# A change to a kernel

A Trainium2 kernel in raw Bass. Each change is traced through the code before it is run; then its result is given, and at the end why.

## The inputs

From the reference program:

~~~python
D_MODEL = 1024
BATCH = 1
SEQ = 256
DEPTH = 2
N_MIXERS = 2
SB_HEADS = 16
SB_HEAD_DIM = D_MODEL // SB_HEADS
SB_BLOCK = 128
RET_HEADS = 4
RET_QK_DIM = D_MODEL // RET_HEADS
RET_V_DIM = 2 * D_MODEL // RET_HEADS
RET_CHUNK = 128
ROPE_BASE = 10000.0
MLP_HIDDEN = 4 * D_MODEL
RMS_EPS = 1e-6
GN_EPS = 1e-6
N_SB_LAYERS = (DEPTH + N_MIXERS - 1) // N_MIXERS
N_RET_LAYERS = DEPTH // N_MIXERS
F32 = jnp.float32
N_A_LAYERS = DEPTH // 2
N_B_LAYERS = DEPTH - N_A_LAYERS
EPS = 1e-6
NEG_INF = -1e30
ROPE_THETA = 10000.0
GLA_HEADS = 4
GLA_DK = D_MODEL // (2 * GLA_HEADS)
GLA_DV = D_MODEL // GLA_HEADS
GLA_GATE_RANK = 16
GLA_TAU = 16.0
GLA_CHUNK = 64
GLA_IN = 2 * GLA_HEADS * GLA_DK + 2 * GLA_HEADS * GLA_DV + GLA_GATE_RANK
NSA_HEADS = 16
NSA_KV_HEADS = 4
NSA_GROUP = NSA_HEADS // NSA_KV_HEADS
NSA_HEAD_DIM = D_MODEL // NSA_HEADS
CMP_BLOCK = 32
CMP_STRIDE = 16
CMP_HIDDEN = 4 * NSA_HEAD_DIM
SEL_BLOCK = 64
SEL_TOPK = 16
WINDOW = 512
NSA_QCHUNK = 32
FFN_DIM = 2816
def setup_inputs(seed=0):
    out = dict(first_inputs(seed))
    for name, value in second_inputs(seed + 1).items():
        if name != "x":
            out[name + "_2"] = value
    return out
def setup_inputs(seed=0):
    import zlib
    import numpy as np
    out = dict(_drawn_inputs(seed))
    spreads = {}
    factors = {'norm_ffn_2': 3.129,
     'gla_norm_2': 4.837,
     'kv_norm_2': 8.0,
     'cmp_pe_k_2': 64.0,
     'cmp_pe_v_2': 64.0,
     'ffn_conv_b_2': 3.095,
     'norm_final_2': 8.678}
    for name, (base, spread) in spreads.items():
        noise = np.random.default_rng([zlib.crc32(name.encode()), seed]).standard_normal(out[name].shape)
        drawn = base * np.exp(spread * noise) if base else spread * noise
        out[name] = __import__('jax').numpy.asarray(drawn.astype(out[name].dtype))
    for name, factor in factors.items():
        out[name] = (out[name] * factor).astype(out[name].dtype)
    return out
~~~

## The kernel

This version passes the check below. Parts that the changes do not touch are left out, as marked.

~~~python
import numpy as np
import concourse.bass as bass
from concourse import mybir
F32 = mybir.dt.float32
F32R = mybir.dt.float32r
I32 = mybir.dt.int32
ALU = mybir.AluOpType
ACT = mybir.ActivationFunctionType
AX = mybir.AxisListType
T = 256
D = 1024
P = 128
TT = T // P
KT = D // P
PIECE = 2048
RING = 3
EPS = 1e-6
NEG = -1e30
SB_HEADS, RET_HEADS, GLA_HEADS, NSA_HEADS, NSA_KV = 16, 4, 4, 16, 4
# ... lines 20 to 22 left out
CMP = 16
# ... lines 24 to 27 left out
S_BALPHA = S_CONV + 2 * FFN_TILES * 8
S_W2K = S_BALPHA + 4
S_W2V = S_W2K + 2 * P
S_PE = S_W2V + 2 * 64
S_ALPHA = S_PE + 2 * 16
S_ID = S_ALPHA + 512
S_TOTAL = S_ID + P
N_LOW = KT * 16
N_GATE = KT * 48
N_TOTAL = N_LOW + N_GATE + 80
TAB = 1100
# ... lines 39 to 41 left out
C_RCOS, C_RSIN, C_SWAP, C_CAUSAL = 0, T, 2 * T, 2 * T + P
C_CADD = C_CAUSAL + 384
C_CMUL = C_CADD + TT * CMP
C_BD = C_CMUL + TT * CMP
# ... lines 46 to 51 left out
G_NSA = 161
G_END = 212
ARENA = 17408
def build(nc, ws, small, narrow, tables, decay, rows, x_in, out):
    from contextlib import ExitStack
    ctx = ExitStack()
    with ctx:
        def sb(name, shape, dt=F32):
            return ctx.enter_context(nc.sbuf_tensor(name, shape, dt))
        def sem(name):
            return ctx.enter_context(nc.semaphore(name))
# ... lines 63 to 65 left out
        x_hi, x_lo = sb("x_hi", [P, KT, T], F32R), sb("x_lo", [P, KT, T], F32R)
        y_hi, y_lo = sb("y_hi", [P, 12, T], F32R), sb("y_lo", [P, 12, T], F32R)
        n_hi, n_lo = sb("n_hi", [P, N_TOTAL], F32R), sb("n_lo", [P, N_TOTAL], F32R)
        sm = sb("sm", [P, S_TOTAL])
        tab = sb("tab", [P, TAB])
# ... lines 71 to 73 left out
        arena = sb("arena", [P, ARENA])
        ps = ctx.enter_context(nc.psum_tensor("ps", [P, 8, 512], F32))
        ident = sm[:, S_ID:S_ID + P]
# ... lines 77 to 80 left out
        def region(at, *dims):
            n = int(np.prod(dims))
            assert at + n <= ARENA, (at, n)
            v = arena[:, at:at + n]
            if len(dims) == 2:
                v = v.rearrange("p (a b) -> p a b", b=dims[1])
            if len(dims) == 3:
                v = v.rearrange("p (a b c) -> p a b c", b=dims[1], c=dims[2])
            return v
# ... lines 90 to 103 left out
        gl_v, gl_r = region(2048, TT, D), region(4096, TT, D)
        gl_c, gl_x, gl_l = region(6144, 4, T), region(7168, 4, T), region(8192, 4, T)
        gl_w = [region(9216 + 1024 * j, 4, T) for j in range(8)]
        gl_a = [region(8192, 4, P), region(8192 + 512, 4, P)]
        def gl_level(v, j):
            return v.rearrange("p a t -> p (a t)").rearrange("p (b n) -> p b n", n=2 << j)
        gl_across = gl_x[:, 0:2, :].rearrange("p a (b c) -> p (a b) c", c=P)
        gl_low = gl_l[0:16, 0, :]
        ns_raw = region(2048, 2, NSA_KV, T)
# ... lines 113 to 120 stand in the diff
        ns_l = region(7208, 2, 2, 2)
        ns_f = region(7216, 2, 2, 2)
        ns_cm, ns_cl = region(7232, TT, 16), region(7264, TT, 16)
        ns_vbd = region(7296, 2, 8, 64)
        ns_kd = region(8320, 2, NSA_KV, T)
        ns_v = region(10368, TT, 512)
        ns_q, ns_qr = region(11392, KT, T), region(13440, KT, T)
        ns_k, ns_t1 = region(15488, 2, 2, T), region(4608, 2, 2, T)
        ns_p = region(15488, 2, 2, 384)
        ns_cs, ns_cp = region(2048, TT, 16, CMP), region(2560, 4, P)
        ns_pre, ns_gt = region(7296, 2, T), region(7808, T)
        ns_xh = y_hi[:, 0:8, :].rearrange("p a t -> p (a t)")[:, 0:1920].rearrange("p (i l n) -> p i l n", i=2, n=60)
        ns_xl = y_lo[:, 0:8, :].rearrange("p a t -> p (a t)")[:, 0:1920].rearrange("p (i l n) -> p i l n", i=2, n=60)
        ns_xhf, ns_xlf = (y[:, 0:8, :].rearrange("p a t -> p (a t)") for y in (y_hi, y_lo))
        loaded = sem("small_loaded")
        x_loaded = [sem(f"x_loaded{t}") for t in range(TT)]
        half_done = sem("first_token_tile_done")
        tab_in, row_in = sem("tables_loaded"), sem("row_loaded")
        weights_in = [sem(f"weights_in{s}") for s in range(RING)]
        hi_ready, lo_ready = sem("piece_hi"), sem("piece_lo")
        done = sem("piece_done")
        n_ready = sem("narrow_split")
        ss_ready, ms_ready, rstd_ready = sem("sumsq_ready"), sem("meansq_ready"), sem("rstd_ready")
        xs_ready, xt_done = sem("xs_ready"), sem("norm_transposed")
        xT_hi, xT_lo = sem("xT_hi"), sem("xT_lo")
        h_ready = sem("h_ready")
        pow_ready = sem("power_ready")
        act_step, dve_step = sem("act_step"), sem("dve_step")
        stored = sem("stored")
        class Evac:
            def __init__(self, name):
                self.freed = sem(name + "_unit_freed")
        def bank(u):
            return 4 + u % 3
# ... lines 155 to 185 left out
        sb_u, rt_u, gl_u, ns_u = Evac("sb"), Evac("ret"), Evac("gla"), Evac("nsa")
        sbz, sbc, sbe, sbl, sbm = sem("sb_z"), sem("sb_clipped"), sem("sb_exp"), sem("sb_log"), sem("sb_softplus")
        sbs, sbt, sbx, sba, sbo, sbv = (sem("sb_masked"), sem("sb_summed"), sem("sb_weights"), sem("sb_wmasked"),
                                        sem("sb_out"), sem("sb_out_copied"))
        mlp_s = [(sem(f"mlp{i}_freed"), sem(f"mlp{i}_hidden"), sem(f"mlp{i}_hi"), sem(f"mlp{i}_square")) for i in range(2)]
        y_h = sem("sb_out_hi")
        ffn_s = [(sem(f"ffn{i}_freed"), sem(f"ffn{i}_hidden"), sem(f"ffn{i}_base"), sem(f"ffn{i}_tap"),
                  sem(f"ffn{i}_silu"), sem(f"ffn{i}_product"), sem(f"ffn{i}_hi")) for i in range(2)]
        rt_qk, rt_sc, rt_dec, rt_o, rt_of, rt_ms, rt_rs, rt_yr, rt_tr, rt_ya, rt_yd = (
            sem("ret_qk"), sem("ret_scores"), sem("ret_decayed"), sem("ret_o"), sem("ret_o_free"),
            sem("ret_var"), sem("ret_rstd"), sem("ret_y"), sem("ret_transposed"), sem("ret_yT_hi"), sem("ret_yT_lo"))
        gl_pj, gl_x_r, gl_e, gl_lg, gl_df, gl_ex, gl_wr, gl_lv, gl_cp, gl_o, gl_s, gl_m, gl_p, gl_yr, gl_tr, gl_ya, gl_yd, gl_rg = (
            sem("gla_small_proj"), sem("gla_logit"), sem("gla_exp"), sem("gla_log"), sem("gla_diff"), sem("gla_decay"),
            sem("gla_w"), sem("gla_level"), sem("gla_level_copied"), sem("gla_o"), sem("gla_sumsq"), sem("gla_meansq"),
# ... lines 200 to 206 stand in the diff
            sem("nsa_tanh"), sem("nsa_gelu"), sem("nsa_cmp_kv"), sem("nsa_kc"), sem("nsa_vbd"), sem("nsa_roped"))
        ns_kdr, ns_cq, ns_ci, ns_ce, ns_cpr, ns_ct, ns_cc = (
            sem("nsa_kd"), sem("nsa_cmp_scores"), sem("nsa_cmp_shifted"), sem("nsa_cmp_exp"), sem("nsa_cmp_p"),
            sem("nsa_cmp_pT"), sem("nsa_cmp_pT_copied"))
        ns_qk, ns_add, ns_mx, ns_ex, ns_co, ns_pr, ns_tp, ns_tc, ns_o, ns_oa, ns_od = (
            sem("nsa_scores"), sem("nsa_masked"), sem("nsa_max"), sem("nsa_exp"), sem("nsa_coef"), sem("nsa_p"),
            sem("nsa_pT"), sem("nsa_pT_copied"), sem("nsa_o"),
            sem("nsa_oT_hi"), sem("nsa_oT_lo"))
        block = ctx.enter_context(nc.Block())
        @block.sync
        def _(sp):
            for t in range(TT):
                sp.dma_start(h[:, t, :], x_in[t * P:(t + 1) * P, :]).then_inc(x_loaded[t], 16)
            def stream(g, turn=None):
                if turn is not None or g >= RING:
                    sp.wait_ge(lo_ready, plus(g - RING + 1, turn, RING))
                src = ws[g] if turn is None else ws[bass.ds(turn * RING + g, 1), :, :].rearrange("a p n -> p (a n)")
                sp.dma_start(ring[:, g % RING, :], src).then_inc(weights_in[g % RING], 16)
# ... lines 225 to 237 left out
        def _(pool):
# ... lines 239 to 263 left out
            for u in range(8):
                dst = rt_q if u < 4 else rt_k
# ... lines 266 to 269 left out
                gp.tensor_tensor(v[:, 1, :], b[:, 0:T], a[:, T:2 * T], ALU.add).then_inc(rt_qk, 1)
# ... lines 271 to 281 left out
            for j in range(8):
# ... lines 283 to 285 left out
                gp.tensor_tensor(w, w, k, ALU.mult).then_inc(gl_wk, 1)
            pool.wait_ge(row_in, 32)
            for t in range(TT):
                pool.wait_ge(gl_sl, t + 1)
                gp.tensor_tensor(gl_r[:, t, :], gl_r[:, t, :], rowg[:, :], ALU.mult).then_inc(gl_rg, 1)
# ... lines 291 to 295 left out
            def ffn(n):
                freed, ready, base, tap, sl, pr, hh = ffn_s[n]
                st = ffn_h[n]
                def up(c, turn):
                    for u in (2 * c, 2 * c + 1):
                        pool.wait_ge(sl, plus(u + 1, turn, 6))
                        gp.tensor_tensor(prod[:, u % 2, :], silu[:, u % 2, :], conv[:, u % 2, 1, :], ALU.mult)\
                          .then_inc(pr, 1)
                        pool.wait_ge(hh, plus(u + 1, turn, 6))
                        i = 4 * (c % 3) + u % 2
                        gp.tensor_tensor(y_lo[:, i, :], prod[:, u % 2, :], y_hi[:, i, :].bitcast(F32), ALU.subtract)\
                          .then_inc(ready, 1)
                st.run(pool, up, lambda c, turn: None)
            ffn(0)
            norm_power(7)
            pool.wait_ge(tab_in, 80)
# ... lines 312 to 318 stand in the diff
            for it in range(16):
                pool.wait_ge(ns_co, it + 1)
                for t in range(2):
                    v = ns_s[:, it % 3, :, P * t:P * t + P * (t + 1)]
                    f = ns_f[:, it % 2, :, t:t + 1].broadcast_to([P, 2, P * (t + 1)])
                    r = gp.tensor_tensor(v, v, f, ALU.mult)
# ... lines 325 to 329 left out
        def _(pe):
            mm = nc.tensor.matmul
# ... lines 332 to 340 left out
            def x_tiles(n, k):
                if k % 2 == 0:
                    pe.wait_ge(xT_lo, 4 * XT_OF[n] + k // 2 + 1)
            def split(g, turn=None, each=0):
                pe.wait_ge(lo_ready, plus(g + 1, turn, each))
            def mm3(o, lh, ll, rh, rl, start, stop):
                mm(o, lh, rh, start=start, stop=False, skip_group_check=True)
                mm(o, lh, rl, start=False, stop=False, skip_group_check=True)
                return mm(o, ll, rh, start=False, stop=stop, skip_group_check=True)
            def transposed(g, u, freed, first=None, turn=None, each=0, units=0):
                split(g, turn, each)
                if u >= 3:
                    pe.wait_ge(freed, plus(u - 2, turn, units))
                s = g % RING
                for j in range(2):
                    for k in range(KT):
                        if first is not None and j == 0:
                            x_tiles(first, k)
                        c = k * 256 + j * P
                        r = mm3(ps[:, bank(u), j * T:(j + 1) * T], w_hi[:, s, c:c + P], w_lo[:, s, c:c + P],
                                x_hi[:, k, :], x_lo[:, k, :], k == 0, k == KT - 1)
                r.then_inc(done, 1)
            def natural(g, u, freed):
                for e in range(2):
# ... lines 365 to 374 left out
                    r.then_inc(done, 1)
            def accumulate(g, tiles, first, last, turn=None, each=0):
# ... lines 377 to 385 left out
                r.then_inc(done, 1)
# ... lines 387 to 551 left out
            norm(6)
            hidden(6, ffn_h[0], ffn_s[0][0], ffn_s[0][1])
            norm(7)
            for u in range(4):
                transposed(G_NSA + u, u, ns_u.freed, first=7 if u == 0 else None)
# ... lines 557 to 633 stand in the diff
            def ns_qk_(it):
                br, pr = it // 8, it % 8
                if it == 0:
                    pe.wait_ge(ns_kdr, 2)
                    pe.wait_ge(ns_qrr, 4)
# ... lines 639 to 654 left out
            def ns_pv_(it):
                br, pr = it // 8, it % 8
                pe.wait_ge(ns_tc, it + 1)
                for i in range(2):
                    v = ns_v[:, :, br * 256 + (pr // 2) * 64:br * 256 + (pr // 2) * 64 + 64]
                    p_ = ns_p[:, it % 2, i, :]
                    o = ps[64 * i:64 * i + 64, pr // 2, (pr % 2) * T:(pr % 2 + 1) * T]
                    first = br == 0 and pr % 2 == 0
                    mm(o, v[:, 0, :], p_[:, 0:T], start=first, stop=False, skip_group_check=True)
                    r = mm(o[:, P:T], v[:, 1, :], p_[:, T:384], start=False, stop=br == 1, skip_group_check=True)
                return r
            ns_qk_(0)
            ns_qk_(1)
            for it in range(16):
                if it + 2 < 16:
# ... lines 670 to 679 stand in the diff
            for i in range(4):
                accumulate(G_NSA + 14 + i, (2 * i, 2 * i + 1), i == 0, i == 3)
            norm(8)
            hidden(8, ffn_h[1], ffn_s[1][0], ffn_s[1][1])
        @block.scalar
        def _(act):
            A = nc.scalar.activation
            steps = [0]
            act.dma_start(sm[:, :], small).then_inc(loaded, 16)
            act.dma_start(narrow_raw, narrow).then_inc(loaded, 16)
            act.dma_start(tab[:, :], tables[0]).then_inc(tab_in, 16)
            act.dma_start(rowg[:, :], rows[0:1, :].partition_broadcast(P)).then_inc(row_in, 16)
            def link(ins):
                steps[0] += 1
                ins.then_inc(act_step, 1)
                act.wait_ge(act_step, steps[0])
            def sumsq(n):
                for t in range(TT):
# ... lines 698 to 701 left out
                    A(xs[:, t, :], h[:, t, :], ACT.Square, accum_out=ssq[:, t:t + 1]).then_inc(ss_ready, 1)
            def hi(g, turn=None, each=0):
                s = g % RING
                act.wait_ge(weights_in[s], 16 * (g // RING + 1) + (0 if turn is None else turn * (16 * each // RING)))
                A(w_hi[:, s, :], ring[:, s, :], ACT.Copy).then_inc(hi_ready, 1)
            def refill(g, turn=None, each=0):
                if g + RING < G_END:
                    act.wait_ge(done, plus(g + 1, turn, each))
                    hi(g + RING, turn, each)
            def norm_tiles(n):
                i = XT_OF[n]
                for b in range(4):
                    act.wait_ge(xt_done, 4 * i + b + 1)
                    for k in (2 * b, 2 * b + 1):
                        c = S_GAIN + GAIN_OF[n] * KT + k
                        r = A(x_hi[:, k, :], ps[:, 4 + b, (k % 2) * T:(k % 2 + 1) * T], ACT.Copy, scale=sm[:, c:c + 1])
                    r.then_inc(xT_hi, 1)
# ... lines 719 to 722 left out
            def evac(u, g, dst, freed, func=ACT.Copy, scale=1.0, after=None):
                if after is not None:
                    act.wait_ge(freed, after)
                act.wait_ge(done, g + 1)
                A(dst, ps[:, bank(u), :], func, scale=scale).then_inc(freed, 1)
            def mlp(n):
                freed, ready, hh, sq = mlp_s[n]
                st = mlp_h[n]
                def up(c, turn):
                    for u in (2 * c, 2 * c + 1):
                        g = st.up(c) + u % 2
                        act.wait_ge(done, plus(g + 1, turn, st.each))
                        if u >= 2:
                            act.wait_ge(ready, plus(u - 1, turn, 6))
                        A(relu[:, u % 2, :], ps[:, bank(u), :], ACT.Relu).then_inc(freed, 1)
# ... lines 738 to 746 left out
            def ffn(n):
                freed, ready, base, tap, sl, pr, hh = ffn_s[n]
# ... lines 749 to 753 left out
                def up(c, turn):
                    for u in (2 * c, 2 * c + 1):
                        g = st.up(c) + u % 2
                        act.wait_ge(done, plus(g + 1, turn, st.each))
                        if u >= 2:
                            act.wait_ge(ready, plus(u - 1, turn, 6))
                        for e in range(2):
                            r = A(conv[:, u % 2, e, :], ps[:, bank(u), e * T:(e + 1) * T], ACT.Identity,
                                  scale=par(u, 4 + e, turn), bias=par(u, 6 + e, turn))
# ... lines 763 to 765 left out
                        A(silu[:, u % 2, :], conv[:, u % 2, 0, :], ACT.Silu).then_inc(sl, 1)
                        act.wait_ge(pr, plus(u + 1, turn, 6))
# ... lines 768 to 779 left out
            for u in range(8):
                if u == 4:
                    act.wait_ge(n_ready, 2)
                evac(u, G_SB + u, (sb_q if u < 4 else sb_k)[:, 2 * (u % 4):2 * (u % 4) + 2, :], sb_u.freed,
                     scale=0.125 if u < 4 else 1.0)
# ... lines 785 to 827 left out
            for i in range(8):
                act.wait_ge(rt_rs, i // 2 + 1)
                v = rt_g[:, i % 2, (i // 2) * 512:(i // 2 + 1) * 512]
                A(v, v, ACT.Copy, scale=rs8[:, i:i + 1]).then_inc(rt_yr, 1)
            for g in range(10):
                if g < 8:
                    act.wait_ge(rt_tr, g + 1)
                    if g >= 6:
                        act.wait_ge(done, G_RET + 24 + g - 6 + 1)
# ... lines 837 to 843 left out
            act.dma_start(tab[:, :], tables[2]).then_inc(tab_in, 16)
# ... lines 845 to 851 left out
            for u in range(1, 5):
                dst = (gl_q if u < 3 else gl_k)[:, 2 * ((u - 1) % 2):2 * ((u - 1) % 2) + 2, :]
# ... lines 854 to 856 left out
            A(gl_l[:, :, :], gl_l[:, :, :], ACT.Exp).then_inc(gl_e, 1)
            act.wait_ge(gl_e, 1)
            A(gl_l[:, :, :], gl_l[:, :, :], ACT.Ln, bias=1.0).then_inc(gl_lg, 1)
            refill(G_GLA + 4)
            for j in range(8):
# ... lines 862 to 864 left out
                A(w, w, ACT.Exp, scale=-1.0 / 16.0).then_inc(gl_ex, 1)
# ... lines 866 to 872 left out
            for t in range(TT):
                act.wait_ge(gl_u.freed, 15)
                A(gl_r[:, t, :], gl_r[:, t, :], ACT.Silu).then_inc(gl_sl, 1)
# ... lines 876 to 882 left out
            for g in range(4):
                act.wait_ge(gl_tr, g + 1)
                A(y_hi[:, 2 * g:2 * g + 2, :], ps[:, g, :].rearrange("p (a t) -> p a t", t=T), ACT.Copy).then_inc(gl_ya, 1)
# ... lines 886 to 889 left out
            act.dma_start(tab[:, :], tables[3]).then_inc(tab_in, 16)
# ... lines 891 to 894 left out
            for u in range(2):
                act.wait_ge(done, G_NSA + u + 1)
                for o in range(2):
                    src = ps[64 * o:64 * o + 64, bank(u), :].rearrange("p (a t) -> p a t", t=T)
                    A(ns_raw[0:64, u, o:o + 3:2, :], src, ACT.Copy)
                    r = A(ns_raw[64:128, u, o:o + 3:2, 0:T - 1], src[:, :, 1:T], ACT.Copy)
                r.then_inc(ns_u.freed, 1)
                refill(G_NSA + u)
            for u in range(2, 4):
                evac(u, G_NSA + u, ns_k[:, u - 2, :, :], ns_u.freed)
                refill(G_NSA + u)
# ... lines 906 to 943 stand in the diff
                    for t in range(2):
                        v = ns_s[:, it % 3, i, P * t:P * t + P * (t + 1)]
                        r = A(v, v, ACT.Exp, bias=ns_m[:, it % 2, i, t:t + 1], accum_out=ns_l[:, it % 2, i, t:t + 1])
                r.then_inc(ns_ex, 1)
            def ns_copy(it):
                act.wait_ge(ns_tp, it + 1)
                A(ns_p[:, it % 2, :, :], ps[:, 6:8, 0:384], ACT.Copy).then_inc(ns_tc, 1)
            ns_exp(0)
# ... lines 952 to 965 stand in the diff
                A(y_hi[:, 2 * g:2 * g + 2, :], ps[:, g, :].rearrange("p (a t) -> p a t", t=T), ACT.Copy)\
                    .then_inc(ns_oa, 1)
            for i in range(3):
                refill(G_NSA + 14 + i)
            norm(8, G_NSA + 17)
# ... lines 971 to 973 left out
        def _(dve):
            V = nc.vector
            steps, residuals = [0], [0]
            def link(ins):
                steps[0] += 1
                ins.then_inc(dve_step, 1)
                dve.wait_ge(dve_step, steps[0])
            def mean_square(n, t):
                dve.wait_ge(ss_ready, 2 * n + t + 1)
                V.tensor_scalar(msq[:, t:t + 1], ssq[:, t:t + 1], 1.0 / D, EPS, ALU.mult, ALU.add).then_inc(ms_ready, 1)
# ... lines 984 to 987 left out
            def refill(g, turn=None, each=0):
                if g + RING < G_END:
                    lo(g + RING, turn, each)
            def norm_tiles(n):
                i = XT_OF[n]
                for b in range(4):
                    dve.wait_ge(xT_hi, 4 * i + b + 1)
                    for k in (2 * b, 2 * b + 1):
                        c = S_GAIN + GAIN_OF[n] * KT + k
                        r = V.scalar_tensor_tensor(x_lo[:, k, :], ps[:, 4 + b, (k % 2) * T:(k % 2 + 1) * T],
                                                   sm[:, c:c + 1], x_hi[:, k, :].bitcast(F32), ALU.mult, ALU.subtract)
                    r.then_inc(xT_lo, 1)
            def scaled(n):
                for t in range(TT):
# ... lines 1002 to 1004 left out
                    V.tensor_scalar(xs[:, t, :], h[:, t, :], rstd[:, t:t + 1], None, ALU.mult).then_inc(xs_ready, 1)
# ... lines 1006 to 1013 left out
            def natural_norm(n, row, dst, ready):
                dve.wait_ge(row_in, 16 * (row + 1))
                for t in range(TT):
# ... lines 1017 to 1019 left out
                    V.scalar_tensor_tensor(dst[:, t, :], h[:, t, :], rstd[:, t:t + 1], rowg[:, :],
                                           ALU.mult, ALU.mult).then_inc(ready, 1)
            def residual(n, g):
                for j in range(4):
# ... lines 1024 to 1026 left out
                    if j == 2:
                        mean_square(n, 0)
                        dve.wait_ge(done, g + 1)
                    v = h[:, j // 2, (j % 2) * 512:(j % 2 + 1) * 512]
                    V.tensor_tensor(v, ps[:, j, :], v, ALU.add).then_inc(h_ready, 1)
            def mlp(n):
                freed, ready, hh, sq = mlp_s[n]
                st = mlp_h[n]
                def up(c, turn):
                    for u in (2 * c, 2 * c + 1):
                        dve.wait_ge(freed, plus(u + 1, turn, 6))
                        v = relu[:, u % 2, :]
                        V.tensor_tensor(square[:, u % 2, :], v, v, ALU.mult).then_inc(sq, 1)
# ... lines 1040 to 1050 left out
            def ffn(n):
                freed, ready, base, tap, sl, pr, hh = ffn_s[n]
# ... lines 1053 to 1121 left out
            for u in range(8):
# ... lines 1123 to 1125 left out
                src = ps[:, bank(u), :].rearrange("p (a t) -> p a t", t=T)
# ... lines 1127 to 1136 left out
            for i in range(8):
# ... lines 1138 to 1141 left out
                V.scalar_tensor_tensor(v, ps[:, i % 4, :], mv[:, i, 0:1], v, ALU.subtract, ALU.mult).then_inc(rt_of, 1)
                if i % 2 == 1:
                    V.tensor_scalar(ms8[:, i - 1:i + 1], mv[:, i - 1:i + 1, 1], EPS, None, ALU.add).then_inc(rt_ms, 1)
# ... lines 1145 to 1187 left out
            for j in range(8):
# ... lines 1189 to 1191 left out
                V.tensor_tensor(w, w, q, ALU.mult).then_inc(gl_wr, 1)
                if j < 5:
                    refill(G_GLA + 7 + j)
            dve.wait_ge(tab_in, 64)
# ... lines 1196 to 1218 left out
                dve.wait_ge(gl_ya, g + 1)
                y_pair(2 * g, g, gl_yd)
            for i in range(2):
                refill(G_GLA + 12 + i)
            residual(6, G_GLA + 15)
            norm(6, G_GLA + 14, G_GLA + 15)
# ... lines 1225 to 1234 stand in the diff
                    o = ns_x[:, i, l, :].rearrange("p (a n) -> p a n", n=15)
# ... lines 1236 to 1315 stand in the diff
                dve.wait_ge(ns_ce, 1)
                link(V.tensor_reduce(cl, c3, AX.X, ALU.add))
                link(V.reciprocal(cl, cl))
                link(V.tensor_tensor(ns_cl[:, :, :], ns_cl[:, :, :], ns_gate[:, :, 0:16], ALU.mult))
                for t in range(TT):
                    r = V.tensor_tensor(ns_cs[:, t, :, :], ns_cs[:, t, :, :], cmask(C_CMUL, t), ALU.mult)
                link(r)
                V.tensor_tensor(c3, c3, cl.unsqueeze(2).broadcast_to([P, 32, CMP]), ALU.mult).then_inc(ns_cpr, 1)
# ... lines 1324 to 1336 left out
            def ns_coef(it):
                dve.wait_ge(ns_ex, it + 1)
                l, f = ns_l[:, it % 2, :, :], ns_f[:, it % 2, :, :]
                link(V.reciprocal(f, l))
                br, pr = it // 8, it % 8
                g = ns_gate[:, :, 16 * (br + 1) + 2 * pr:16 * (br + 1) + 2 * pr + 2].rearrange("p t h -> p h t")
                V.tensor_tensor(f, f, g, ALU.mult).then_inc(ns_co, 1)
            ns_scores(0)
            ns_coef(0)
            ns_scores(1)
# ... lines 1347 to 1358 stand in the diff
            for i in range(2):
                refill(G_NSA + 14 + i)
            residual(8, G_NSA + 17)
            norm(8, G_NSA + 16, G_NSA + 17)
            ffn(1)
            residual(9, G_FFN[1] + 32)
# ... lines 1365 to 1403 left out
def kernel(**inputs):
# ... lines 1405 to 1408 left out
    def cols(w, c):
        ws.append(w[:, c].reshape(KT, P, 256).transpose(1, 0, 2).reshape(P, PIECE))
# ... lines 1411 to 1442 left out
    mixer(a["w_ret_in"][0], 8, 8, a["w_ret_out"][0])
    mlp(1)
    mixer(a["gla_w_in_2"][0], 4, 4, a["gla_w_o_2"][0])
    ffn(0)
    kv, win = a["nsa_w_kv_2"], a["nsa_w_in_2"][0]
# ... lines 1448 to 1458 stand in the diff
    ws = np.stack(ws)
    assert len(ws) == G_END
    small = np.zeros((P, S_TOTAL), np.float32)
    for g, v in enumerate((a["g_mix"][0], a["g_mlp"][0], a["g_mix"][1], a["g_mlp"][1], a["norm_mix_2"][0],
                           a["norm_ffn_2"][0], a["kv_norm_2"], a["norm_mix_2"][1], a["norm_ffn_2"][1])):
        small[:, S_GAIN + g * KT:S_GAIN + (g + 1) * KT] = v.reshape(KT, P).T
# ... lines 1465 to 1490 left out
~~~

## The check

Each version is built for the chip and then run in the instruction-level simulator with its race detector on. The run must end, and the outputs must be finite and agree with the reference within bounds. A version can fail by a data race, a semaphore race, a deadlock, NaN or inf, wrong values, a read of memory that it has not written, or a refusal by the build. The simulator fills memory that was never written with NaN and refuses most reads of bytes that still belong to an earlier tile.

## Change 1, to the kernel above

~~~diff
--- before.py
+++ after.py
@@ -113,8 +113,8 @@
         ns_x = region(4096, 2, 16, 60)
         ns_t2 = region(4096, 2, T)
         ns_s = region(4096, 3 * 2, 384).rearrange("p (s i) n -> p s i n", i=2)
-        ns_h = region(6016, 4, 2, 64)
-        ns_hv = region(6528, 2, 2, P)
+        ns_h = region(0, 4, 2, 64)
+        ns_hv = region(512, 2, 2, P)
         ns_kc = region(3072, NSA_KV, 2 * CMP)
         ns_gate = region(7104, TT, 48)
         ns_m = region(7200, 2, 2, 2)
@@ -200,7 +200,7 @@
             sem("gla_rstd"), sem("gla_y"), sem("gla_transposed"), sem("gla_yT_hi"), sem("gla_yT_lo"), sem("gla_gate"))
         gl_mx, gl_az, gl_wk = sem("gla_softplus"), sem("gla_tree_zero"), sem("gla_w_keys")
         gl_sl, ns_xf, ns_xhr = sem("gla_silu"), sem("nsa_blocks_f32"), sem("nsa_blocks_hi")
-        ns_cos = sem("nsa_cos_product")
+        ns_cos, ns_cqa = sem("nsa_cos_product"), sem("nsa_cmp_scores_copied")
         ns_prr, ns_gtr = sem("nsa_inner_hidden"), sem("nsa_gates_transposed")
         ns_pj, ns_xr, ns_hd, ns_sq, ns_u1, ns_th, ns_hr, ns_kv, ns_kcr, ns_vr, ns_qrr = (
             sem("nsa_small_proj"), sem("nsa_blocks"), sem("nsa_hidden"), sem("nsa_square"), sem("nsa_inner"),
@@ -312,7 +312,7 @@
             pool.wait_ge(ns_xr, 2)
             rcos = tab[:, C_RCOS:C_RCOS + T].unsqueeze(1).broadcast_to([P, 2, T])
             for i in range(6):
-                pool.wait_ge(ns_u.freed, 4 if i < 2 else 8 + i)
+                pool.wait_ge(ns_u.freed, 4 if i < 2 else 6 + i)
                 dst, raw = (ns_t1[:, i, :, :], ns_k[:, i, :, :]) if i < 2 else \
                     (ns_qr[:, 2 * (i - 2):2 * (i - 2) + 2, :], ns_q[:, 2 * (i - 2):2 * (i - 2) + 2, :])
                 gp.tensor_tensor(dst, raw, rcos, ALU.mult).then_inc(ns_cos, 1)
@@ -557,77 +557,81 @@
             natural(G_NSA + 4, 4, ns_u.freed)
             pe.wait_ge(ns_u.freed, 6)
             norm("7b")
+            for k in range(KT):
+                x_tiles("7b", k)
+                c = N_LOW + 48 * k
+                r = mm3(ps[:, bank(6), 0:T], n_hi[:, c:c + P], n_lo[:, c:c + P], x_hi[:, k, :], x_lo[:, k, :],
+                        k == 0, k == KT - 1)
+            r.then_inc(ns_pj, 1)
+            for u in range(7, 11):
+                transposed(G_NSA - 1 + u, u, ns_u.freed)
+                if u == 7:
+                    pe.wait_ge(ns_gtr, 1)
+                    for t in range(TT):
+                        r = nc.tensor.transpose(ps[:, bank(6), T + t * 64:T + t * 64 + 48],
+                                                ns_gt[0:48, t * P:(t + 1) * P], ident[0:48, 0:48])
+                    r.then_inc(ns_pj, 1)
+            pe.wait_ge(tab_in, 80)
+            swap = tab[:, C_SWAP:C_SWAP + P]
+            def ns_swap(i):
+                pe.wait_ge(ns_u.freed, 9 + i)
+                src = ns_k[:, i, :, :] if i < 2 else ns_q[:, 2 * (i - 2):2 * (i - 2) + 2, :]
+                mm(ps[:, bank(11 + i), :], swap, src, start=True, stop=True).then_inc(ns_pj, 1)
+            for i in range(3):
+                if i == 2:
+                    pe.wait_ge(ns_u.freed, 11)
+                ns_swap(i)
             pe.wait_ge(ns_xr, 2)
             for i in range(2):
                 for e in range(2):
-                    g = G_NSA + 6 + 2 * i + e
+                    g = G_NSA + 10 + 2 * i + e
                     split(g)
                     s = g % RING
                     for l in range(8):
                         w, x = l * 256, (16 * i + 8 * e + l) * 60
-                        r = mm3(ps[:, i, 0:256], ns_xhf[:, x:x + P], ns_xlf[:, x:x + P],
+                        r = mm3(ps[:, 2 + i, 0:256], ns_xhf[:, x:x + P], ns_xlf[:, x:x + P],
                                 w_hi[:, s, w:w + 256], w_lo[:, s, w:w + 256], e + l == 0, e * l == 7)
                     r.then_inc(done, 1)
-            pe.wait_ge(tab_in, 80)
-            swap = tab[:, C_SWAP:C_SWAP + P]
-            def ns_swap(u, src):
-                pe.wait_ge(ns_u.freed, u - 2)
-                mm(ps[:, bank(u), :], swap, src, start=True, stop=True).then_inc(ns_pj, 1)
-            for i in range(2):
-                ns_swap(6 + i, ns_k[:, i, :, :])
-            pe.wait_ge(ns_u.freed, 6)
-            for k in range(KT):
-                x_tiles("7b", k)
-                c = N_LOW + 48 * k
-                r = mm3(ps[:, bank(8), 0:T], n_hi[:, c:c + P], n_lo[:, c:c + P], x_hi[:, k, :], x_lo[:, k, :],
-                        k == 0, k == KT - 1)
-            r.then_inc(ns_pj, 1)
-            for u in range(9, 13):
-                transposed(G_NSA + 1 + u, u, ns_u.freed)
-                if u == 9:
-                    pe.wait_ge(ns_gtr, 1)
-                    for t in range(TT):
-                        r = nc.tensor.transpose(ps[:, bank(8), T + t * 64:T + t * 64 + 48],
-                                                ns_gt[0:48, t * P:(t + 1) * P], ident[0:48, 0:48])
-                    r.then_inc(ns_pj, 1)
-                    for i in range(2):
-                        pe.wait_ge(ns_prr, i + 1)
-                        for c in range(2):
-                            r = nc.tensor.transpose(ps[:, i, 256 + c * 64:256 + c * 64 + 60],
-                                                    ns_pre[0:60, i, c * P:(c + 1) * P], ident[0:60, 0:60])
-                        r.then_inc(ns_hd, 1)
-            pe.wait_ge(ns_hr, 2)
-            for c in range(2):
-                r = mm(ps[:, 2, 0:64], sm[:, S_W2K + c * P:S_W2K + (c + 1) * P], ns_h[:, 2, c, :],
-                       start=c == 0, stop=c == 1)
-            r.then_inc(ns_kv, 1)
-            for i in range(2):
-                ns_swap(13 + i, ns_q[:, 2 * i:2 * i + 2, :])
-            pe.wait_ge(ns_hr, 3)
-            for g in range(2):
+                    if 2 * i + e < 3:
+                        ns_swap(3 + 2 * i + e)
+            def ns_hidden_t():
+                for i in range(2):
+                    pe.wait_ge(ns_prr, i + 1)
+                    for c in range(2):
+                        r = nc.tensor.transpose(ps[:, 2 + i, 256 + c * 64:256 + c * 64 + 60],
+                                                ns_pre[0:60, i, c * P:(c + 1) * P], ident[0:60, 0:60])
+                    r.then_inc(ns_hd, 1)
+            def ns_cmp_kv():
+                pe.wait_ge(ns_hr, 3)
                 for c in range(2):
-                    r = mm(ps[:, 3, g * 64:(g + 1) * 64], ns_hv[:, g, c, :],
-                           sm[:, S_W2V + c * 64:S_W2V + (c + 1) * 64], start=c == 0, stop=c == 1)
-            r.then_inc(ns_kv, 1)
-            for i in range(2, 4):
-                ns_swap(13 + i, ns_q[:, 2 * i:2 * i + 2, :])
-            pe.wait_ge(ns_kcr, 1)
-            for t in range(TT):
-                for pr in range(NSA_HEADS // 2):
-                    c = t * T + pr * 2 * CMP
-                    r = mm(ps[:, 7, c:c + 2 * CMP], ns_q[:, pr, t * P:(t + 1) * P], ns_kc[:, pr // 2, :],
-                           start=True, stop=True)
-            r.then_inc(ns_cq, 1)
+                    r = mm(ps[:, 2, 384:448], sm[:, S_W2K + c * P:S_W2K + (c + 1) * P], ns_h[:, 2, c, :],
+                           start=c == 0, stop=c == 1)
+                r.then_inc(ns_kv, 1)
+                for g in range(2):
+                    for c in range(2):
+                        r = mm(ps[:, 3, 384 + g * 64:384 + (g + 1) * 64], ns_hv[:, g, c, :],
+                               sm[:, S_W2V + c * 64:S_W2V + (c + 1) * 64], start=c == 0, stop=c == 1)
+                r.then_inc(ns_kv, 1)
+            def ns_cmp_qk():
+                pe.wait_ge(ns_kcr, 1)
+                pe.wait_ge(ns_vr, 2)
+                pe.wait_ge(ns_tc, 4)
+                for t in range(TT):
+                    for pr in range(NSA_HEADS // 2):
+                        c = t * T + pr * 2 * CMP
+                        r = mm(ps[:, 7, c:c + 2 * CMP], ns_q[:, pr, t * P:(t + 1) * P], ns_kc[:, pr // 2, :],
+                               start=True, stop=True)
+                r.then_inc(ns_cq, 1)
+                pe.wait_ge(ns_cqa, 1)
             def ns_cmp_t():
                 pe.wait_ge(ns_cpr, 1)
-                pe.wait_ge(ns_tc, 8)
+                pe.wait_ge(ns_tc, 11)
                 for i in range(4):
                     r = nc.tensor.transpose(ps[:, 7, i * P:(i + 1) * P],
                                             ns_cs[:, i % 2, 8 * (i // 2):8 * (i // 2) + 8, :], ident)
                 r.then_inc(ns_ct, 1)
                 pe.wait_ge(ns_cc, 1)
             def ns_cmp_v():
-                pe.wait_ge(ns_vr, 2)
                 for pr in range(NSA_HEADS // 2):
                     mm(ps[:, pr // 2, (pr % 2) * T:(pr % 2 + 1) * T], ns_vbd[:, pr // 4, 2 * (pr % 4):2 * (pr % 4) + 2, :],
                        ns_cp[:, 2 * (pr // 4):2 * (pr // 4) + 2, :], start=False, stop=False, skip_group_check=True)
@@ -670,10 +674,16 @@
                     ns_qk_(it + 2)
                 if it:
                     ns_pv_(it - 1)
-                if it == 8:
+                if it == 4:
+                    ns_cmp_qk()
+                if it == 11:
                     ns_cmp_t()
                 ns_t_(it)
-                if it == 8:
+                if it == 0:
+                    ns_hidden_t()
+                if it == 2:
+                    ns_cmp_kv()
+                if it == 11:
                     ns_cmp_v()
             ns_pv_(15).then_inc(ns_o, 1)
             pe.wait_ge(ns_od, 4)
@@ -906,38 +916,41 @@
             refill(G_NSA + 4)
             for t in range(TT):
                 evac(4 + t, G_NSA + 5, ns_v[:, t, :], ns_u.freed)
-            for i in range(2):
-                act.wait_ge(ns_xf, i + 1)
-                A(ns_xh[:, i, :, :], ns_x[:, i, :, :], ACT.Copy).then_inc(ns_xhr, 1)
             refill(G_NSA + 5)
             norm_tiles("7b")
+            act.wait_ge(ns_pj, 1)
+            A(ns_gt[0:48, :], ps[0:48, bank(6), 0:T], ACT.Sigmoid).then_inc(ns_gtr, 1)
+            act.wait_ge(ns_pj, 2)
+            A(ns_gate[:, :, :], ps[:, bank(6), T:T + 128].rearrange("p (t n) -> p t n", n=64)[:, :, 0:48],
+              ACT.Copy).then_inc(ns_u.freed, 1)
+            for u in range(7, 11):
+                evac(u, G_NSA - 1 + u, ns_q[:, 2 * (u - 7):2 * (u - 7) + 2, :], ns_u.freed, scale=0.125)
+                refill(G_NSA - 1 + u)
+                if u == 7:
+                    for i in range(2):
+                        act.wait_ge(ns_xf, i + 1)
+                        A(ns_xh[:, i, :, :], ns_x[:, i, :, :], ACT.Copy).then_inc(ns_xhr, 1)
             for i in range(2):
-                refill(G_NSA + 6 + 2 * i)
-                act.wait_ge(done, G_NSA + 8 + 2 * i)
-                A(ns_pre[0:60, i, :], ps[0:60, i, 0:256], ACT.Copy).then_inc(ns_prr, 1)
-                refill(G_NSA + 7 + 2 * i)
-            act.wait_ge(ns_pj, 3)
-            A(ns_gt[0:48, :], ps[0:48, bank(8), 0:T], ACT.Sigmoid).then_inc(ns_gtr, 1)
-            act.wait_ge(ns_u.freed, 8)
-            act.wait_ge(ns_pj, 4)
-            A(ns_gate[:, :, :], ps[:, bank(8), T:T + 128].rearrange("p (t n) -> p t n", n=64)[:, :, 0:48],
-              ACT.Copy).then_inc(ns_u.freed, 1)
-            for u in range(9, 13):
-                evac(u, G_NSA + 1 + u, ns_q[:, 2 * (u - 9):2 * (u - 9) + 2, :], ns_u.freed, scale=0.125)
-                refill(G_NSA + 1 + u)
-                if u == 9:
-                    for i in range(2):
-                        act.wait_ge(ns_hd, i + 1)
-                        x = ps[:, i, 256:384].rearrange("p (c n) -> p c n", n=64)[:, :, 0:60]
-                        A(ns_h[:, i, :, 0:60], x, ACT.Square).then_inc(ns_sq, 1)
-                    for i in range(2):
-                        act.wait_ge(ns_u1, i + 1)
-                        A(ns_h[:, i, :, 0:60], ns_h[:, i, :, 0:60], ACT.Tanh, scale=0.7978845608028654).then_inc(ns_th, 1)
-            act.wait_ge(ns_kv, 1)
-            for o in range(2):
-                r = A(ns_kc[64 * o:64 * o + 64, :, CMP * o:CMP * o + CMP],
-                      ps[64 * o:64 * o + 64, 2, 0:64].rearrange("p (a n) -> p a n", n=CMP), ACT.Copy, scale=0.5)
-            r.then_inc(ns_kcr, 1)
+                refill(G_NSA + 10 + 2 * i)
+                act.wait_ge(done, G_NSA + 12 + 2 * i)
+                A(ns_pre[0:60, i, :], ps[0:60, 2 + i, 0:256], ACT.Copy).then_inc(ns_prr, 1)
+                if i == 0:
+                    refill(G_NSA + 11)
+            def ns_gelu_square():
+                for i in range(2):
+                    act.wait_ge(ns_hd, i + 1)
+                    x = ps[:, 2 + i, 256:384].rearrange("p (c n) -> p c n", n=64)[:, :, 0:60]
+                    A(ns_h[:, i, :, 0:60], x, ACT.Square).then_inc(ns_sq, 1)
+            def ns_gelu_tanh():
+                for i in range(2):
+                    act.wait_ge(ns_u1, i + 1)
+                    A(ns_h[:, i, :, 0:60], ns_h[:, i, :, 0:60], ACT.Tanh, scale=0.7978845608028654).then_inc(ns_th, 1)
+            def ns_cmp_keys():
+                act.wait_ge(ns_kv, 2)
+                for o in range(2):
+                    r = A(ns_kc[64 * o:64 * o + 64, :, CMP * o:CMP * o + CMP],
+                          ps[64 * o:64 * o + 64, 2, 384:448].rearrange("p (a n) -> p a n", n=CMP), ACT.Copy, scale=0.5)
+                r.then_inc(ns_kcr, 1)
             def ns_exp(it):
                 act.wait_ge(ns_mx, it + 1)
                 for i in range(2):
@@ -952,14 +965,22 @@
             for it in range(16):
                 if it:
                     ns_copy(it - 1)
-                if it == 8:
+                if it == 3:
+                    ns_cmp_keys()
+                if it == 11:
                     act.wait_ge(ns_ct, 1)
                     A(ns_cp[:, :, :], ps[:, 7, :], ACT.Copy).then_inc(ns_cc, 1)
                 if it + 1 < 16:
                     ns_exp(it + 1)
+                if it == 1:
+                    ns_gelu_square()
                 if it == 2:
+                    ns_gelu_tanh()
+                if it == 6:
                     act.wait_ge(ns_ci, 1)
                     A(ns_cs[:, :, :, :], ns_cs[:, :, :, :], ACT.Exp).then_inc(ns_ce, 1)
+                if it == 8:
+                    refill(G_NSA + 13)
             ns_copy(15)
             act.wait_ge(ns_o, 1)
             for g in range(4):
@@ -1225,10 +1246,11 @@
             ffn(0)
             residual(7, G_FFN[0] + 32)
             norm(7, G_FFN[0] + 32)
+            dve.wait_ge(tab_in, 80)
+            for g in range(6):
+                refill(G_NSA + g)
+            norm_tiles("7b")
             link(V.memset(ns_h[:, 2:4, :, :], 0.0))
-            dve.wait_ge(tab_in, 80)
-            for g in range(4):
-                refill(G_NSA + g)
             for i in range(2):
                 dve.wait_ge(ns_u.freed, i + 1)
                 for l in range(16):
@@ -1236,80 +1258,82 @@
                     pe_ = sm[:, S_PE + 16 * i + l:S_PE + 16 * i + l + 1]
                     r = V.tensor_scalar(o, ns_raw[:, i, :, 2 * l:2 * l + 16 * 14 + 1:16], pe_, None, ALU.add)
                 r.then_inc(ns_xf, 1)
-            refill(G_NSA + 4)
+            refill(G_NSA + 6)
             for i in range(2):
                 dve.wait_ge(ns_xhr, i + 1)
                 V.tensor_tensor(ns_xl[:, i, :, :], ns_x[:, i, :, :], ns_xh[:, i, :, :].bitcast(F32), ALU.subtract)\
                  .then_inc(ns_xr, 1)
-            refill(G_NSA + 5)
-            norm_tiles("7b")
-            link(V.memset(ns_kc[:, :, :], 0.0))
-            for g in range(6, 10):
+            for g in range(7, 10):
                 refill(G_NSA + g)
+            dve.wait_ge(ns_xr, 2)
+            V.memset(ns_kc[:, :, :], 0.0)
             rsin = tab[:, C_RSIN:C_RSIN + T].unsqueeze(1).broadcast_to([P, 2, T])
+            def ns_sin(i):
+                dve.wait_ge(ns_pj, 3 + i)
+                dve.wait_ge(ns_u.freed, 11 + i)
+                V.tensor_tensor(ns_t2[:, :, :], ps[:, bank(11 + i), :].rearrange("p (a t) -> p a t", t=T), rsin,
+                                ALU.mult).then_inc(ns_u.freed, 1)
+                dve.wait_ge(ns_u.freed, 12 + i)
+                dve.wait_ge(ns_cos, i + 1)
             for i in range(2):
-                dve.wait_ge(ns_pj, i + 1)
-                dve.wait_ge(ns_u.freed, 6 + i)
-                V.tensor_tensor(ns_t2[:, :, :], ps[:, bank(6 + i), :].rearrange("p (a t) -> p a t", t=T), rsin,
-                                ALU.mult).then_inc(ns_u.freed, 1)
-                dve.wait_ge(ns_u.freed, 7 + i)
-                dve.wait_ge(ns_cos, i + 1)
+                ns_sin(i)
                 for o in range(2):
                     for d in range(2):
                         r = V.tensor_tensor(ns_kd[64 * d:64 * d + 64, i, o:o + 3:2, :],
                                             ns_t1[64 * o:64 * o + 64, i, :, :], ns_t2[64 * o:64 * o + 64, :, :], ALU.add)
                 r.then_inc(ns_kdr, 1)
                 dve.wait_ge(ns_kdr, i + 1)
-            refill(G_NSA + 10)
-            for i in range(2):
-                x = ps[:, i, 256:384].rearrange("p (c n) -> p c n", n=64)[:, :, 0:60]
-                a = ns_h[:, i, :, 0:60]
-                dve.wait_ge(ns_sq, i + 1)
-                link(V.tensor_scalar(a, a, 0.044715, 1.0, ALU.mult, ALU.add))
-                V.tensor_tensor(a, x, a, ALU.mult).then_inc(ns_u1, 1)
-            for i in range(2):
-                dve.wait_ge(ns_th, i + 1)
-                o = ns_h[:, 2 + i, :, :].rearrange("p c (a n) -> p c a n", n=CMP)
-                for c in range(2):
-                    r = V.scalar_tensor_tensor(o[:, c, :, 0:15], ns_h[:, i, c, 0:60].rearrange("p (a n) -> p a n", n=15),
-                                               1.0, ps[:, i, 256 + c * 64:256 + c * 64 + 60].rearrange("p (a n) -> p a n", n=15),
-                                               ALU.add, ALU.mult)
-                r.then_inc(ns_hr, 1)
-            dve.wait_ge(ns_hr, 2)
-            for g in range(2):
-                for c in range(2):
-                    src = ns_h[:, 3, c, :].rearrange("p (a n) -> p a n", n=CMP)[:, 2 * g:2 * g + 2, :]
-                    dst = ns_hv[:, g, c, :].rearrange("p (a b n) -> p a b n", b=4, n=CMP)
-                    r = V.tensor_copy(dst, src.unsqueeze(2).broadcast_to([P, 2, 4, CMP]))
-            r.then_inc(ns_hr, 1)
-            for g in range(11, 14):
-                refill(G_NSA + g)
             for i in range(4):
-                dve.wait_ge(ns_pj, 5 + i)
-                dve.wait_ge(ns_u.freed, 13 + i)
-                V.tensor_tensor(ns_t2[:, :, :], ps[:, bank(13 + i), :].rearrange("p (a t) -> p a t", t=T), rsin,
-                                ALU.mult).then_inc(ns_u.freed, 1)
-                dve.wait_ge(ns_u.freed, 14 + i)
-                dve.wait_ge(ns_cos, 3 + i)
+                ns_sin(2 + i)
                 v = ns_qr[:, 2 * i:2 * i + 2, :]
                 V.tensor_tensor(v, v, ns_t2[:, :, :], ALU.add).then_inc(ns_qrr, 1)
                 dve.wait_ge(ns_qrr, i + 1)
-            dve.wait_ge(ns_kv, 2)
-            for g in range(2):
-                V.tensor_tensor(ns_vbd[:, g, :, :],
-                                ps[:, 3, g * 64:(g + 1) * 64].unsqueeze(1).broadcast_to([P, 8, 64]),
-                                tab[:, C_BD:C_BD + 8].unsqueeze(2).broadcast_to([P, 8, 64]), ALU.mult).then_inc(ns_vr, 1)
+                if i == 0:
+                    refill(G_NSA + 10)
+            def ns_gelu_inner():
+                for i in range(2):
+                    x = ps[:, 2 + i, 256:384].rearrange("p (c n) -> p c n", n=64)[:, :, 0:60]
+                    a = ns_h[:, i, :, 0:60]
+                    dve.wait_ge(ns_sq, i + 1)
+                    link(V.tensor_scalar(a, a, 0.044715, 1.0, ALU.mult, ALU.add))
+                    V.tensor_tensor(a, x, a, ALU.mult).then_inc(ns_u1, 1)
+            def ns_gelu():
+                for i in range(2):
+                    dve.wait_ge(ns_th, i + 1)
+                    o = ns_h[:, 2 + i, :, :].rearrange("p c (a n) -> p c a n", n=CMP)
+                    for c in range(2):
+                        x = ps[:, 2 + i, 256 + c * 64:256 + c * 64 + 60].rearrange("p (a n) -> p a n", n=15)
+                        r = V.scalar_tensor_tensor(o[:, c, :, 0:15],
+                                                   ns_h[:, i, c, 0:60].rearrange("p (a n) -> p a n", n=15),
+                                                   1.0, x, ALU.add, ALU.mult)
+                    r.then_inc(ns_hr, 1)
+                dve.wait_ge(ns_hr, 2)
+                for g in range(2):
+                    for c in range(2):
+                        src = ns_h[:, 3, c, :].rearrange("p (a n) -> p a n", n=CMP)[:, 2 * g:2 * g + 2, :]
+                        dst = ns_hv[:, g, c, :].rearrange("p (a b n) -> p a b n", b=4, n=CMP)
+                        r = V.tensor_copy(dst, src.unsqueeze(2).broadcast_to([P, 2, 4, CMP]))
+                r.then_inc(ns_hr, 1)
+            def ns_cmp_values():
+                dve.wait_ge(ns_kv, 2)
+                for g in range(2):
+                    V.tensor_tensor(ns_vbd[:, g, :, :],
+                                    ps[:, 3, 384 + g * 64:384 + (g + 1) * 64].unsqueeze(1).broadcast_to([P, 8, 64]),
+                                    tab[:, C_BD:C_BD + 8].unsqueeze(2).broadcast_to([P, 8, 64]), ALU.mult).then_inc(ns_vr, 1)
             c3 = ns_cs[:, :, :, :].rearrange("p t h n -> p (t h) n")
             cm = ns_cm[:, :, :].rearrange("p t h -> p (t h)")
             cl = ns_cl[:, :, :].rearrange("p t h -> p (t h)")
             def cmask(c, t):
                 return tab[:, c + t * CMP:c + (t + 1) * CMP].unsqueeze(1).broadcast_to([P, 16, CMP])
-            dve.wait_ge(ns_cq, 1)
-            for t in range(TT):
-                r = V.tensor_tensor(ns_cs[:, t, :, :], ps[:, 7, t * T:(t + 1) * T].rearrange("p (h n) -> p h n", n=CMP),
-                                    cmask(C_CADD, t), ALU.add)
-            link(r)
+            def ns_cmp_scores():
+                dve.wait_ge(ns_cq, 1)
+                for t in range(TT):
+                    r = V.tensor_tensor(ns_cs[:, t, :, :],
+                                        ps[:, 7, t * T:(t + 1) * T].rearrange("p (h n) -> p h n", n=CMP),
+                                        cmask(C_CADD, t), ALU.add)
+                r.then_inc(ns_cqa, 1)
             def ns_cmp_shift():
+                dve.wait_ge(ns_cqa, 1)
                 link(V.tensor_reduce(cm, c3, AX.X, ALU.max))
                 V.tensor_tensor(c3, c3, cm.unsqueeze(2).broadcast_to([P, 32, CMP]), ALU.subtract).then_inc(ns_ci, 1)
             def ns_cmp_p():
@@ -1347,12 +1371,22 @@
             for it in range(16):
                 if it + 2 < 16:
                     ns_scores(it + 2)
+                if it == 1:
+                    ns_gelu_inner()
+                if it == 4:
+                    ns_cmp_scores()
                 if it + 1 < 16:
                     ns_coef(it + 1)
-                if it == 1:
+                if it == 2:
+                    ns_gelu()
+                if it == 3:
+                    ns_cmp_values()
+                if it == 5:
                     ns_cmp_shift()
-                if it == 4:
+                if it == 7:
                     ns_cmp_p()
+                if it in (6, 8, 9):
+                    refill(G_NSA + {6: 11, 8: 12, 9: 13}[it])
             for g in range(4):
                 dve.wait_ge(ns_oa, g + 1)
                 y_pair(2 * g, g, ns_od)
@@ -1448,11 +1482,11 @@
     for j in (0, 1, 2, 4):
         cols(kv, slice(256 * j, 256 * (j + 1)))
     both(np.concatenate([kv[:, 256 * 3:256 * 4], kv[:, 256 * 5:256 * 6]], 1), 0)
+    for j in range(4):
+        cols(win, slice(256 * j, 256 * (j + 1)))
     for w in (a["cmp_k_w1_2"], a["cmp_v_w1_2"]):
         for r in (0, 1024):
             ws.append(w[r:r + 1024].reshape(8, P, 256).transpose(1, 0, 2).reshape(P, PIECE))
-    for j in range(4):
-        cols(win, slice(256 * j, 256 * (j + 1)))
     for r in range(0, D, 256):
         rows_(a["nsa_w_o_2"][0], r)
     ffn(1)
~~~

### Trace

1. Hunks in order.
 - `ns_h` and `ns_hv` move from arena 6016/6528 to 0..511 and 512..1023.
 - Semaphore `ns_cqa` is new.
 - The pool rope wait becomes `6 + i` for q.
 - PE: the gate projection takes bank(6), q units are 7..10, and swaps are units 11..16. The compression MLP moves to groups 10..13 in banks 2,3. Its transposes, second layer and scores move into the 16-trip loop at trips 0, 2, 4, 11.
 - ACT and DVE: the same work is reordered, with refills at loop trips.
 - Host: the `win` pieces now come before the `cmp_*_w1` pieces.

2. Weight order. The host appends kv 0..3, both 4..5, win 6..9, cmp 10..13, w_o 14..17. PE uses `transposed(G_NSA - 1 + u)` for u=7..10, pieces 6..9, then `G_NSA + 10 + 2 * i + e`, pieces 10..13. `accumulate` still starts at 14, so the indices agree.

3. Unit counts on `ns_u.freed`. Units 0..5 give 6, the gate copy 7, q evacuations 8..11, and six `ns_sin` calls 12..17. PE unit 9 (bank 4) waits `u - 2` = 7, the gate copy. Unit 10 (bank 5) waits 8, unit 7. Swap 0 (bank 6) waits 9, unit 8; swap 1 (bank 4) waits 10; swap 2 (bank 5) waits 11; swap 3 (bank 6) waits 12, which is sin 0; swap 5 (bank 5) waits 14, sin 2. Every bank reuse has its reader behind it. Could DVE and ACT increments be confused? DVE increments only after `dve.wait_ge(ns_u.freed, 11 + i)`, so all ACT increments come first. Pool waits 8, 9, 10, 11 for q units 7..10. The total of 17 equals the old total, so a left-out wait on it would still be met.

4. `ns_pj`. Gate 1, gate transpose 2, swaps 3..8; `ns_sin(i)` waits 3+i. Total is 8 as before. Bank 4 holds transpose tile b=0 of "7b" when the gate matmuls begin; `x_tiles("7b", 0)` waits for DVE's `xT_lo`, itself after ACT's read. Unit 7's bank 5 is covered by the later `x_tiles` calls.

5. Refill deadlock. DVE `refill(0..5)` makes lo of 3..8 before `norm_tiles("7b")`; piece 8 needs ACT `refill(G_NSA + 5)`, which is before ACT's `norm_tiles` and needs only done 6, from `natural`. ACT waits `ns_xf` after evac 7 and refill 6; DVE writes `ns_xf` needing only freed 1 and 2. DVE then does lo 9, for which ACT has already issued hi 9. lo 10..12 follow `ns_xr`, with hi 10..12 issued at u=8..10.

6. Piece 13: DVE `refill(G_NSA + 10)` follows sin 2, which needs swap 2 (before the compression groups), so PE group 3 can get it. Swap 3 sits after group 0, swap 4 after group 1, swap 5 after group 2 and needs sin 2. No cycle. ACT hi 13, 14, 15 come from refills 10, 11, 12; hi 16 at trip 8 after done 14. DVE lo 14, 15, 16 come at trips 6, 8, 9. Stream 16 needs lo of 13, already made. The sequence closes.

7. Arena bytes. The `ns_h` memset at 0..511 now follows `norm_tiles("7b")`; the occupant of 0 is in left-out lines. If it is the normalized input, its PE transposes finished behind `xt_done`, `xT_hi`. `ns_s` at 4096..6399 used to overlap `ns_h` at 6016, which explains the move, since the GELU now overlaps the loop. `ns_x` (4096..6015) is dead after `ns_xr` 2, which DVE and pool both wait for. `ns_t1`, `ns_t2` are consumed by DVE before `ns_scores(0)`. `ns_kc` (3072) lies in dead `ns_raw`; its memset carries no increment, yet ACT's write follows `ns_kv`, hence `ns_hr` 3 by a later DVE instruction on a strict FIFO queue. `ns_vbd` (7296..8319) covers `ns_pre` and `ns_gt`; both were read by PE before `ns_kv` 2.

8. Trips 0 to 3. PE trip 0: `ns_hidden_t` waits `ns_prr`, which ACT raised before `ns_exp(0)`; it writes columns 256..379 of banks 2,3. ACT trip 1 squares after `ns_exp(2)`; DVE trip 1 `ns_gelu_inner` waits for `ns_sq`, after `ns_scores(3)`. ACT trip 2 tanh needs `ns_u1` from DVE trip 1. DVE trip 2 `ns_coef(3)` needs `ns_exp(3)`, issued before the tanh. `ns_gelu` then raises `ns_hr` to 3. PE trip 2 `ns_cmp_kv` waits for 3 and writes columns 384..447 of bank 2 and 384..511 of bank 3. Could its start clear live data? The Trainium skill's PSUM page says the start flag clears bits, not data, and DVE's reads precede `ns_hr` 3. ACT trip 3 and DVE trip 3 read banks 2 and 3 separately.

9. Do `ns_pv_` writes to banks 2,3 collide with those reads? Bank is `pr // 2`: pv 0..3 use banks 0,1; pv 4, issued at trip 5, first uses bank 2. PE trip 4 waits for `ns_kcr` 1 and `ns_vr` 2, so ACT and DVE are finished. pv 4 and pv 6 have `first` true for both partition halves, so old bits clear.

10. Bank 7 at trip 4. `pe.wait_ge(ns_tc, 4)` puts ACT's copies 0..3 behind; matmuls write 512 columns; PE waits `ns_cqa` 1 before `ns_t_(4)`. DVE at trip 4 does `ns_scores(6)` (qk 6 is issued before `ns_cmp_qk`), then waits `ns_cq`. `ns_vr` came at DVE trip 3. No cycle. ACT `ns_copy(4)` comes at trip 5.

11. Trips 5 to 11. Shift at DVE 5 waits `ns_cqa`; Exp at ACT 6; `ns_cmp_p` at DVE 7 waits `ns_ce`. PE trip 11 waits `ns_cpr` and tc 11; ACT trip 11 copies 10 first, then waits `ns_ct` and raises `ns_cc`. `ns_cmp_v` accumulates with `start=False` after pv 10, so all br 0 starts are past and pv 15 still follows. Totals stay whole.

12. Operands: ACT and DVE read PSUM, pool touches SBUF only, transposes keep their 60- and 48-sized identity slices. `ns_gate` is written before freed 7, which DVE has passed before any `ns_coef`.

13. Forecast: no fault met. The riskiest new access is the compression work in banks 2,3 beside the running attention; `pe.wait_ge(ns_vr, 2)` with `pe.wait_ge(ns_kcr, 1)` closes it. What remains open is the left-out bodies of `ns_qk_`, `ns_t_` and the arena names at 0. A pass is expected.

Verdict before the run: it passes the check (chance of passing: 82 in 100).

### Result

The version passed the check.

## Why change 1 passed

A near version failed with a data race:

~~~text
RaceCondition: Single-core race (core 0)
READ(arena) without proper synchronization with prior op WRITE(arena) which is DVE instruction #583, but this READ is only synchronized with DVE instructions through #582.
Prior Instruction I-10591 : DVE Memset wait:S[dve_step]>=18 out=[dt.float32@arena_set+3072:[[17408, 128], [1, 128]]] mode=Const constant=0 
[cut]
~~~

From that version to this one:

~~~diff
--- before.py
+++ after.py
@@ -1252,5 +1252,4 @@
             norm_tiles("7b")
             link(V.memset(ns_h[:, 2:4, :, :], 0.0))
-            V.memset(ns_kc[:, :, :], 0.0)
             for i in range(2):
                 dve.wait_ge(ns_u.freed, i + 1)
@@ -1268,4 +1267,5 @@
                 refill(G_NSA + g)
             dve.wait_ge(ns_xr, 2)
+            V.memset(ns_kc[:, :, :], 0.0)
             rsin = tab[:, C_RSIN:C_RSIN + T].unsqueeze(1).broadcast_to([P, 2, T])
             def ns_sin(i):
~~~

`ns_kc` begins at arena column 3072 and is 128 columns wide, 3072..3199. `ns_raw` covers 2048..4095, and its `i = 1` half starts exactly at 3072, so the memset lands on raw values of the second unit. DVE reads these in `V.tensor_scalar(o, ns_raw[:, i, :, 2 * l:...], ...)`.

In this version `dve.wait_ge(ns_xr, 2)` stands directly before `V.memset(ns_kc[:, :, :], 0.0)`. `ns_xr` rises after `ns_xhr`, which ACT raises after `ns_xf` 2, and the last read raises `ns_xf`. Every raw read has finished by then.

The near version put the memset after `link(V.memset(ns_h[:, 2:4, :, :], 0.0))` and before those reads. The message names a DVE Memset at `arena_set+3072`, 128 wide, waiting for `dve_step`, which is that link's wait. The read is synchronized with DVE only through #582, one instruction earlier. The message does not name the reader; likely it is the `i = 1` `tensor_scalar`. The memset has no increment, and the wait between the two, `dve.wait_ge(ns_u.freed, i + 1)`, does not cover it. The Trainium skill's VectorE page says a DVE read after a DVE write is not made safe by program order. Even if ordered, that placement would zero raw inputs (not run). In the kernel before the change the memset stood after the `ns_xl` loop.

On a chip. No chip run of this version is shown, and a pass in the simulator leaves that open.

The trace in hindsight. The forecast was right. Step 7 came nearest: it placed `ns_kc` in "dead `ns_raw`" and cited `ns_xr` 2, but only for `ns_x`, and did not show what makes `ns_raw` dead at the memset. Step 13 named the work in banks 2,3 as the riskiest access instead.

One false statement, in step 7: "The `ns_h` memset at 0..511". The line clears `ns_h[:, 2:4, :, :]`, columns 256..511 of the region at 0.

The counts in steps 2 to 6 and 8 to 11 stand when recounted. The open doubts, the left-out bodies of `ns_qk_` and `ns_t_` and the earlier occupant of column 0, are settled by the pass for the simulator only.

To carry over. When a memset moves within an engine's stream, map its columns onto every arena view that shares them, and find the semaphore wait that puts the last read of the old contents before it.
